# A change to a kernel

A Trainium2 kernel in raw Bass. Each change is traced through the code before it is run; then its result is given, and at the end why.

## The inputs

From the reference program:

~~~python
D_MODEL = 1024
BATCH = 1
SEQ = 256
DEPTH = 1
CHUNK = 64
N_MEM = 256
EPS = 1e-6
NEG_INF = -1e30
N_NORMS = 6
BRANCH_DIM = D_MODEL // 2
N_BRANCH = 3
HEAD_DIM = 64
A_Q_HEADS = BRANCH_DIM // HEAD_DIM
A_KV_HEADS = 2
A_GROUP = A_Q_HEADS // A_KV_HEADS
A_Q_DIM = A_Q_HEADS * HEAD_DIM
A_KV_DIM = A_KV_HEADS * HEAD_DIM
WINDOW = 128
WINDOW_CHUNKS = WINDOW // CHUNK
ATT_BLOCK = 128
SGU_CHUNK = 128
SGU_GROUPS = 4
SGU_DIM = BRANCH_DIM
SGU_GROUP_DIM = SGU_DIM // SGU_GROUPS
POOL_WINDOWS = (2, 4, 8, 16)
POOL_GROUPS = 4
POOL_DIM = BRANCH_DIM
POOL_GROUP_DIM = POOL_DIM // POOL_GROUPS
IN_SIZES = (A_Q_DIM, A_KV_DIM, A_KV_DIM, SGU_DIM, SGU_DIM, POOL_DIM, N_BRANCH * D_MODEL)
IN_DIM = A_Q_DIM + 2 * A_KV_DIM + 2 * SGU_DIM + POOL_DIM + N_BRANCH * D_MODEL
MEM_HEADS = 4
MEM_HEAD_DIM = 128
MEM_DIM = MEM_HEADS * MEM_HEAD_DIM
D_FF = 4 * D_MODEL
DEPTH_2 = 2
N_A = DEPTH_2 // 2
N_B = DEPTH_2 - N_A
N_HEADS = D_MODEL // HEAD_DIM
N_META = 16
BLOCK = 128
CONV_WIDTH = 3
def setup_inputs(seed=0):
    out = dict(first_inputs(seed))
    for name, value in second_inputs(seed + 1).items():
        if name != "x":
            out[name + "_2"] = value
    return out
def setup_inputs(seed=0):
    import zlib
    import numpy as np
    out = dict(_drawn_inputs(seed))
    spreads = {}
    factors = {'attn_sinks': 8.0,
     'norm_mix_g_2': 5.196,
     'norm_ffn_g_2': 4.959,
     'ffn_conv_b_2': 8.0,
     'rw_w1_2': 8.0,
     'rw_w2_2': 8.0,
     'rw_a0_2': 4.356,
     'rw_a1_2': 4.645,
     'rw_a2_2': 4.725,
     'rw_lnx_g_2': 64.0,
     'rw_lnx_b_2': 64.0,
     'kv_norm_g_2': 26.658,
     'final_norm_g_2': 8.082}
    for name, (base, spread) in spreads.items():
        noise = np.random.default_rng([zlib.crc32(name.encode()), seed]).standard_normal(out[name].shape)
        drawn = base * np.exp(spread * noise) if base else spread * noise
        out[name] = __import__('jax').numpy.asarray(drawn.astype(out[name].dtype))
    for name, factor in factors.items():
        out[name] = (out[name] * factor).astype(out[name].dtype)
    return out
~~~

## The kernel

This version passes the check below. Parts that the changes do not touch are left out, as marked.

~~~python
from contextlib import ExitStack
from dataclasses import dataclass
import numpy as np
import concourse.bass as bass
from concourse import mybir
ALU = mybir.AluOpType
ACT = mybir.ActivationFunctionType
F32 = mybir.dt.float32
AX_X = mybir.AxisListType.X
P = 128
D = 1024
KT = D // P
S = 256
META = 16
L = S + META
RING = 8
BLK = 8 * P
# ... lines 18 to 20 left out
GB = 4
# ... lines 22 to 24 left out
F2 = 2816 // P
# ... lines 26 to 32 left out
FIRST = {}
_n = 0
for _name, _count in STREAM:
    FIRST[_name] = _n
    _n += _count
N_BLOCKS = _n
COLS = {}
# ... lines 40 to 44 left out
    COLS[_name] = _n
    _n += _count
N_COLS = _n
# ... lines 48 to 50 left out
def shape_constants():
# ... lines 52 to 73 left out
    back = np.zeros((P, KT, P))
# ... lines 75 to 84 left out
    at, n = {}, 0
    for k, v in parts.items():
        at[k] = (n, n + v.shape[1])
# ... lines 88 to 90 left out
N_CONSTS = CONST_AT["stick_mask"][0]
class Chain:
    def __init__(self, eng, sem):
        self.eng, self.sem, self.n, self.loop = eng, sem, 0, None
    def __call__(self, ins):
        ins.then_inc(self.sem, 1)
# ... lines 97 to 103 left out
class Marks:
    def __init__(self, sem, names):
        self.sem, self.names, self.next = sem, names.split(), 0
    def reach(self, ins, name):
        assert self.names[self.next % len(self.names)] == name, (self.names[self.next], name)
        self.next += 1
        ins.then_inc(self.sem, 1)
    def wait(self, eng, name, it=None):
        n = self.names.index(name) + 1
        eng.wait_ge(self.sem, n if it is None else it * len(self.names) + n)
class Steps:
    def __init__(self, sem, steps):
        self.sem, self.at, n = sem, {}, 0
        for step in steps.split():
            name, count = step.split(":")
            self.at[name], n = n, n + int(count)
    def wait(self, eng, name, n=1):
        eng.wait_ge(self.sem, self.at[name] + n)
@dataclass
class Seven:
    first: int
    t: int
    groups: list
    banks: tuple
    place: dict
    i0: int
    n: int
    off: int
    own: bool
    chained: tuple = ()
    chain0: int = 0
    order: tuple = (1, 6, 7, 4, 5, 2, 3)
    marks: tuple = (6, 4, 2)
    pair0: int = 0
    group0: int = 0
    sums0: int = 0
    def block(self, i, g=0):
        return self.first + 2 * (len(self.groups) * i + g)
    def pair(self, i):
        return self.pair0 + self.nth(i)
    def group(self, i, g):
        return self.group0 + len(self.groups) * self.nth(i) + g
    def pairs(self):
        return self.chained or range(self.i0, self.n)
    def nth(self, i):
        return self.chained.index(i) if self.chained else i - self.i0
    def two_before(self, i):
        return (self.chained[self.nth(i) - 2] if self.nth(i) >= 2 else -1) if self.chained else i - 2
    def turn(self, i):
        return self.nth(i) % 2 if self.chained else i % 2
    def taken(self, i):
        return self.off + 2 * (self.two_before(i) + 1)
class Space:
    def __init__(self, tensor, width):
        self.t, self.width, self.at = tensor, width, 0
# ... lines 159 to 170 left out
def program(nc, stream, x_t, mem_t, meta_t, cols_d, consts_d, sinks_d, ws_t, b_sp, w_pool,
            w1_d, a1_d, g1_d, w2_d, a2_d, g2_d, out_t):
    with ExitStack() as ctx:
        def sem(name):
            return ctx.enter_context(nc.semaphore(name))
        ring = ctx.enter_context(nc.sbuf_tensor("ring", [P, RING, BLK], F32))
        consts = ctx.enter_context(nc.sbuf_tensor("consts", [P, N_CONSTS], F32))
        cols = ctx.enter_context(nc.sbuf_tensor("cols", [P, N_COLS], F32))
        res = ctx.enter_context(nc.sbuf_tensor("res", [P, KT, L], F32))
        small = ctx.enter_context(nc.sbuf_tensor("small", [P, 64], F32))
        rs = ctx.enter_context(nc.sbuf_tensor("rs", [P, L], F32))
        width = (212863 // 4) - (RING * BLK + N_CONSTS + N_COLS + KT * L + 64 + L) - 16
        width -= width % 8
        arena = ctx.enter_context(nc.sbuf_tensor("arena", [P, width], F32))
        ps = ctx.enter_context(nc.psum_tensor("ps", [P, 8, 512], F32))
# ... lines 186 to 193 left out
        def over(a, n):
            return a.unsqueeze(1).to_broadcast([P, n, a.shape[1]])
# ... lines 196 to 251 left out
        used = sem("blocks_used")
# ... lines 253 to 259 left out
        sqd, summed, rooted, normed = sem("squared"), sem("summed"), sem("rooted"), sem("normed")
# ... lines 261 to 277 left out
        stored = sem("stored")
        NORM = {n: i + 1 for i, n in enumerate(
            ["mem", "in", "sgu", "out", "hm", "ym", "hf", "yf",
             "r1", "f1", "kv", "f2", "fin"])}
        T2 = L // 2
        K0 = META - 4
        L2 = L - K0
        def tokens(name):
            return slice(K0 if name in ("sb_q", "sb_o", "ffb_up", "ffb_down", "ffb") else 0, L)
        def compact(buf):
            n = buf.shape[1]
            return buf.rearrange("p n t -> p (n t)")[:, 0:n * L2].rearrange("p (n t) -> p n t", n=n)
        EVEN_FIRST, EVEN_MARKS = (1, 5, 2, 3, 6, 7, 4), (5, 2, 6)
        SPLIT = {1: (0, 0), 6: (0, 1), 7: (1, 0), 4: (1, 1), 5: (2, 0), 2: (2, 1), 3: (3, 0)}
        WIDE = {7: (0, 0), 5: (0, 1), 4: (1, 0), 3: (1, 1), 1: (2, 0), 6: (2, 1), 2: (2, 2)}
        WIDE_UP = {7: (0, 0), 5: (0, 1), 4: (0, 2), 3: (0, 3), 6: (1, 0), 2: (1, 1), 1: (2, 0)}
# ... lines 294 to 300 stand in the diff
        SEVEN, n_pairs, n_groups, n_sums = {}, 0, 0, 0
        for name, y, sums in (("gate", Seven(FIRST["in"] + 6, P, [4], (2, 0), TIGHT, 0, IN_PAIRS, 0, True), 1),
                              ("out", Seven(FIRST["out"], P, [4], (0, 2), TIGHT, 0, 4, GB, True, order=EVEN_FIRST,
                                            marks=EVEN_MARKS), 2),
                              ("mem_k", Seven(FIRST["mem_kv"], P, [4], (4, 6), TIGHT, 0, 2, GB, False, order=EVEN_FIRST,
                                              marks=EVEN_MARKS), 0),
                              ("upq", Seven(FIRST["up"], P, [4], (3, 0), WIDE_UP, UH // 2, FF // 2, -UH, True), 1),
# ... lines 308 to 319 stand in the diff
            n_pairs, n_groups = n_pairs + len(y.pairs()), n_groups + len(y.groups) * len(y.pairs())
            n_sums += sums
        def product_at(y, i, p, more=1):
# ... lines 323 to 327 left out
        products, w_summed, p1_kept, x_summed = sem("products"), sem("weights_summed"), sem("p1_kept"), sem("x_summed")
# ... lines 329 to 331 left out
        two = Space(arena, width)
# ... lines 333 to 343 left out
        two.at = 4 * KT * L
        twa, twa_back, tg1_first, tg0 = two.take(L), two.take(L), two.take(L), s16b
        two.at = lora_at
# ... lines 347 to 354 left out
        two.at = lora_at
# ... lines 356 to 370 left out
        two.at = lora_at + KT * (64 + 64 + 160) + 4 * D + 4 * KT * L
        en = two.take(KT, L)
        dec = two.take(KT, NC)
        two.at = chunk_at
        gram = [two.take(KT, 2, 2 * CH) for _ in range(NC)]
        gram = gram[2:] + gram[:2]
        low = [two.take(KT, 2, CH) for _ in range(2)]
        uv = [two.take(KT, 2, CH) for _ in range(2)]
        rhs_ = two.take(2, KT // 2 * CH)
        states = [two.take(KT, CH) for _ in range(2)]
        tmt = [two.take(KT * CH) for _ in range(NC)]
        two.at = lw_at
        tm = [two.take(KT * CH) for _ in range(2)]
        ysb = [two.take(KT * CH) for _ in range(2)]
        assert two.at <= lw_at + KT * L
        three = Space(arena, width)
        hf = three.take(KT, L)
        sqb = three.take(KT, L)
        cu = three.take(4, L)
        act2 = three.take(F2, L)
# ... lines 391 to 396 stand in the diff
        at += 3 * F2 // 2 * (L // 2)
        WSUM["ffn"] = [arena[:, at + 2048 * n:at + 2048 * (n + 1)].rearrange("p (n k m) -> p n k m", n=4, k=4)
                       for n in range(2)]
        assert at + 4096 <= KT * L * 7 + 4 * L + F2 * L
        act2_at = KT * L * 2 + 4 * L
        act2_4 = arena[:, act2_at:act2_at + F2 * L].rearrange("p (k b t) -> p k b t", k=F2 // 2, b=2)
        at = KT * L * 7 + 4 * L + F2 * L
        QUADS["ffn"] = [arena[:, at + 2 * L * n:at + 2 * L * (n + 1)].rearrange("p (n t) -> p n t", n=4)
                        for n in range(2)]
        uu_of, cu_of, act2_of = [{"ffa": x, "ffb": compact(x)} for x in (uu, cu, act2)]
        SRC = {"down": act_up4, "ffa_down": act2_4,
# ... lines 408 to 410 left out
        at = three.at
# ... lines 412 to 468 left out
        four.at = KT * L
# ... lines 470 to 473 left out
        assert four.at <= KT * L * 2 + 4 * L + F2 * L
        ZC = [0, L2, L2 + L - P]
# ... lines 476 to 481 left out
        for name in ("upq", "rw_r", "rw_k", "rw_v", "lora", "exp_kk", "exp_rk", "rw_o", "ffa_up", "ffa_down",
                     "sb_k", "sb_v", "sb_q", "sb_o", "ffb_up", "ffb_down"):
            ev[name] = sem("ev_" + name)
        ld_l = sem("ld_lora")
        mixed, mix_part, gated = sem("mixed"), sem("mixed_slices"), sem("gated")
        lora_mm, head_mm = sem("lora_mm"), sem("head_mm")
# ... lines 488 to 494 stand in the diff
        y_dve = Steps(sem("y_dve"), "gated_a:4 gated_b:1")
        TA, TB = META + CH * (NC - 2), CH
        PART_A, PART_B = slice(0, TA), slice(TA, L)
# ... lines 498 to 500 left out
        assert head_at + 2 * P <= width
# ... lines 502 to 537 left out
        ffc, ffs, ffm = sem("conv_tap"), sem("conv_silu"), sem("conv_product")
        res_sq, res_scaled, sq_added = sem("res_squared"), sem("res_scaled"), sem("squares_added")
        conv_done = sem("conv_summed")
        hq_scaled, final = sem("queries_scaled"), sem("final_slices")
        k_z, k_vt, k_vk, k_soft, k_zr, k_l1, k_l, k_sfx, k_arg, k_w, k_o, k_od = [
# ... lines 543 to 561 stand in the diff
                if i < 3:
                    pe.wait_ge(sq_part, i + 1)
                else:
                    pe.wait_ge(sqd, 4)
# ... lines 566 to 576 left out
            pool2.wait(pe, "wa_scaled")
# ... lines 578 to 584 left out
            pe.wait_ge(rooted, 9)
# ... lines 586 to 636 left out
            pool2.wait(pe, "g2_filled")
# ... lines 638 to 697 left out
            def total_of(i, bank):
                pe.wait_ge(sq_added, i + 1)
                at = slice(K0 if i >= 2 else 0, L)
                mm(gps(bank, L - at.start), const("mean"), sqb[:, 0, at], True, False)
                if i == 3:
                    pe.wait_ge(res_sq, 8 * i + 7)
                    mm(gps(bank, L - at.start), const("mean"), sqb[:, 6, at], False, False)
                pe.wait_ge(res_sq, 8 * i + 8)
                mm(gps(bank, L - at.start), const("mean"), sqb[:, 7, at], False, True).then_inc(summed, 1)
            def ffn(name, i, before):
                up, down = name + "_up", name + "_down"
                pe.sem_inc(ev[up], GB)
                pe.wait_ge(ev[before], GB + 6)
                for m in range(F2):
                    if m in CHAINED:
                        if m == 3:
                            pe.wait_ge(rooted, 10 + i)
                        seven_products(pe, mm, up, only=m)
                        continue
                    for s in (2 * m, 2 * m + 1):
# ... lines 718 to 721 left out
                        elif m:
                            pe.wait_ge(ev[up], GB + s - (3 if m - 1 in CHAINED else 1))
                        for k in range(KT):
                            if s == 0:
                                pe.wait_ge(res_scaled, 8 * i + k + 1)
                            at = tokens(name)
                            last = mm(gps(3 + 4 * (s % 2), L - at.start), ring[:, b % RING, k * P:(k + 1) * P],
# ... lines 729 to 735 stand in the diff
            pe.wait_ge(ev["ffa_up"], GB + 2 * F2)
            pe.sem_inc(ev["sb_k"], GB)
            pe.wait_ge(ev["ffa_down"], 6)
            tiles("sb_k", FIRST["sb_k"], 2, hf, L, bank0=4, norm=lambda k: pe.wait_ge(res_scaled, 8 + k + 1),
                  after=lambda: total_of(1, 7))
# ... lines 741 to 751 left out
            tiles("sb_o", FIRST["sb_o"], 2, compact(oT), L2)
            seven_products(pe, mm, "sb_o")
            ffn("ffb", 2, "sb_o")
            total_of(3, 4)
        def seven_products(pe, mm, name, second=None, only=None, within=None, ahead=None):
            y = SEVEN[name]
            scaled = bool(y.chained) and only >= SCALED_FROM
            b11, b12, b21, b22 = x_quarters(name, scaled)
            t1, t2, t3, t4 = x_summed_quarters(name, scaled)
            x_of = {1: b11, 2: b21, 3: b22, 4: t4, 5: t1, 6: t2, 7: t3}
# ... lines 762 to 768 stand in the diff
                if second and i == y.i0 + 1:
                    second()
                for g, n in enumerate(y.groups):
# ... lines 772 to 779 left out
                    if i == y.i0 and not ahead:
                        pe.wait_ge(x_summed, y.sums0 + {"down": g + 1, "ffa_down": 2 * g + 2, "ffb_down": 2 * g + 2,
# ... lines 782 to 809 left out
        def keep_first_product(act, name, i):
            y = SEVEN[name]
            act.wait_ge(products, 3 * y.pair(i) + (3 if y.place[2][0] == y.place[1][0] and not y.chained else 1))
# ... lines 813 to 815 left out
        def keep_fifth_product(act, name, i):
            y = SEVEN[name]
            act.wait_ge(products, 3 * y.pair(i) + 2)
            nc.scalar.copy(QUADS[name][y.turn(i)][:, 3, 0:y.t], product_at(y, i, 5)).then_inc(partial_kept, 1)
        def keep_partial_sum(act, name, i, n):
            y = SEVEN[name]
            if n == 2:
                act.wait_ge(products, 3 * y.pair(i) + 3)
            else:
                act.wait_ge(used, y.block(i + 1))
            nc.scalar.copy(QUADS[name][y.turn(i)][:, n - 1, 0:y.t], product_at(y, i, 1)).then_inc(partial_kept, 1)
# ... lines 827 to 843 left out
        def x_sums(link, tt, name, at=slice(None), scaled=False, count=True):
            b11, b12, b21, b22 = [x[:, at, :] for x in x_quarters(name, scaled)]
            t1, t2, t3, t4 = [x[:, at, :] for x in x_summed_quarters(name, scaled)]
            link(tt(t1, b12, b11, ALU.subtract))
            link(tt(t2, b22, t1, ALU.subtract))
            tt(t3, b22, b12, ALU.subtract)
            last = tt(t4, b21, t2, ALU.subtract)
            if count:
                last.then_inc(x_summed, 1)
        def seven_vector(dve, tt, name, quads, then=None, ready=1):
# ... lines 854 to 863 left out
        def chunk_tensor(pe, mm, value):
# ... lines 865 to 878 left out
            def grams(c):
                for hq in range(2):
                    if c == 0 and hq == 0:
                        pe.wait_ge(scan_fed, 1)
                    if c:
                        pe.wait_ge(gram_masked, 4 * (c - 1) + 2 * hq + 2)
# ... lines 885 to 1187 left out
        def second_scalar(act, link, f, root):
# ... lines 1189 to 1209 left out
            def lora_kept(j, bank):
                act.wait_ge(lora_mm, j + 1)
                if j < 16:
                    n = j // 2
                    ins = f((bb if j % 2 else lw)[:, n, :], gps(bank), ACT.Sigmoid, bias=col("a0" if j % 2 else "w0", n))
                else:
                    ins = cp(gg[:, j - 16, :], gps(bank))
                ins.then_inc(ev["lora"], 1)
# ... lines 1218 to 1222 left out
            for i in range(4):
                if i == 3:
# ... lines 1225 to 1227 left out
                    f(en, cum, ACT.Exp, scale=-1.0).then_inc(decays_up, 1)
# ... lines 1229 to 1266 left out
            ffn_scalar(act, f, root, "ffb", 1, 12)
            nc.scalar.preload_act_table_set("natural_log_exp_and_others")
            residual_scalar(act, f, "ffb_down", ("fin_g", 0), seven=0)
            root(4, slice(0, L2), which=13)
        def residual_scalar(act, f, name, gain, seven):
            for j in range(KT):
                if j % 2 == 0 and j >= 2 * seven:
                    keep_first_product(act, name, j // 2)
                act.wait_ge(ev[name], SEVEN[name].off + j + 1)
                at = tokens(name)
# ... lines 1277 to 1302 stand in the diff
                if c < NC - 1:
                    act.wait_ge(turned, 2 * c + 1)
                    if c >= 2:
                        act.wait_ge(p_ready, c - 1)
                    for n in range(2):
                        src = ps[:, 6 + n, :].rearrange("p (q a j) -> p q a j", q=KT // 2, a=2)
                        dst = low[c % 2][:, 4 * n:4 * n + 4, :, :]
                        if c:
                            ins = cp(dst, src)
                        else:
                            ins = f(dst, src, ACT.Copy, scale=const("meta_rows")[:, 0:1])
                        ins.then_inc(low_copied, 1)
# ... lines 1315 to 1320 left out
            def keep(c, m=1):
                li = LEVELS.index(m) + 1 if m > 1 else 0
                act.wait_ge(u_ready[c % 2], past(c, 1) + li + 1)
                part = (lambda x: x) if c else first_half
                cp(part(tm[c % 2]), part(ps[:, 2 * (c % 2), :])).then_inc(t_kept[c % 2], 1)
# ... lines 1326 to 1343 left out
            def inverse(name, bank, part, t):
                y_pe.wait(act, "sum_" + name)
                link(f(s16a[:, part], ps[:, bank, 0:t], ACT.Ln, bias=gn_eps_c, scale=1.0 / 64))
                f(s16a[:, part], s16a[:, part], ACT.Exp, scale=-0.5).then_inc(y_act.sem, 1)
# ... lines 1348 to 1398 left out
        def stick_scalar(act, f, t):
            if t < KT:
# ... lines 1401 to 1406 left out
                f(e, e, ACT.Exp, scale=-1.0).then_inc(k_soft, 1)
# ... lines 1408 to 1412 left out
        def second_vector(dve, link, v, tt, stt, ts, inverse_root, take):
# ... lines 1414 to 1471 left out
            for q in range(KT):
                ins = v.tensor_tensor_scan(cum[:, q, :], const("scan"), lw[:, q, :], 0.0, ALU.mult, ALU.add)
# ... lines 1474 to 1520 left out
            def gate(name, src, part, ns):
                tt(kkn[:, ns, part], src, gg[:, ns, part], ALU.mult).then_inc(y_dve.sem, 1)
# ... lines 1523 to 1549 left out
            def quads_to_res(name, i, which, queries=False):
# ... lines 1551 to 1556 left out
                def add_squares(j):
                    dve.wait_ge(res_sq, 8 * which + j)
# ... lines 1559 to 1589 left out
            def quads_scaled(name, i, dst):
# ... lines 1591 to 1603 left out
                tt(dst, dst, over(rs[:, at], 2), ALU.mult).then_inc(ev[name], 2)
# ... lines 1605 to 1625 left out
            dve.wait_ge(res_scaled, 8 * 1)
# ... lines 1627 to 1631 left out
            dve.wait_ge(res_scaled, 8 * 2)
            x_sums(link, tt, "sb_k")
            inverse_root(11)
            for j in range(2):
                dve.wait_ge(used, FIRST["sb_k"] + j + 1)
                tt(kT[:, j, :], gps(4 + j), rs[:, 0:L], ALU.mult).then_inc(ev["sb_k"], 1)
# ... lines 1638 to 1645 left out
            for t in range(KT + 2):
                stick_vector(dve, t, tt, stt, ts, cpv)
            dve.wait_ge(k_od, KT)
            x_sums(link, tt, "sb_o")
# ... lines 1650 to 1652 left out
            weight_sums(dve, tt, "ffb_up", 1, 0)
            dve.wait_ge(res_scaled, 8 * 3)
            x_sums(link, tt, "ffb_up")
            inverse_root(12)
            ffn_vector(dve, link, tt, stt, "ffb", 1, quads_chained)
# ... lines 1658 to 1672 stand in the diff
                else:
                    for s in (2 * m, 2 * m + 1):
                        dve.wait_ge(used, b + s + 1)
                        tt(uu[:, s % 4, :], gps(3 + 4 * (s % 2), width), rs[:, 0:width], ALU.mult).then_inc(ev[up], 1)
                if m + 2 in CHAINED:
                    weight_sums(dve, tt, up, m + 2, 0)
                if m == 2:
                    for j in range(4):
                        last = tt(hf_scaled[name][:, 2 * j:2 * j + 2, :], hf[:, 2 * j:2 * j + 2, tokens(name)],
                                  over(rs[:, 0:width], 2), ALU.mult)
                    link(last)
                if m == 4:
# ... lines 1685 to 1707 stand in the diff
            ident = over(const("ident64"), KT)
            def blocks_of_row(x):
                return x.rearrange("p (q j) -> p q j", q=KT)
            def grams(c):
                for hq in range(2):
                    dve.wait_ge(gram_ready, 2 * c + hq + 1)
                    for p in range(2):
                        tt(gram[c][:, 4 * hq:4 * hq + 4, p, :],
                           ps[:, 4 + 2 * hq + p, :].rearrange("p (q j) -> p q j", q=4),
                           over(const("causal" if c else "causal0"), 4), ALU.mult).then_inc(gram_masked, 1)
# ... lines 1718 to 1840 left out
        def stick_vector(dve, t, tt, stt, ts, cpv):
# ... lines 1842 to 1851 left out
            if t >= 2:
                dve.wait_ge(k_o, t - 1)
                cpv(compact(oT)[:, t - 2, :], ps[:, 6, 0:L2]).then_inc(k_od, 1)
            if t < KT:
                dve.wait_ge(used, value_block(t) + 1)
                tt(vT[:, t, :], ps[:, 3 - t % 2, 0:L], rs[:, 0:L], ALU.mult).then_inc(ev["sb_v"], 1)
# ... lines 1858 to 1864 left out
            if t < KT:
                dve.wait_ge(k_soft, 3 * t + 3)
                dve.wait_ge(k_l1, t + 1)
                stt(out=ll[b], in0=ll[b], scalar=-1.0, in1=e, op0=ALU.mult, op1=ALU.subtract).then_inc(k_l, 1)
        block = ctx.enter_context(nc.Block())
        @block.sync
        def _(sp):
            gains = COLS["g_norm"] + 8
            sp.dma_start(cols[:, 0:gains], cols_d[:, 0:gains]).then_inc(ld_gains, 16)
            sp.dma_start(ring[:, 0, :], stream[0]).then_inc(landed[0], 16)
            sp.dma_start(merged[:, 6:8, :], x_t[:, 6:8, :]).then_inc(ld_x[3], 16)
            sp.dma_start(cols[:, gains:], cols_d[:, gains:]).then_inc(ld_cols, 16)
            for b in range(1, RING):
                sp.dma_start(ring[:, b, :], stream[b]).then_inc(landed[b], 16)
            def in_order(b0, b1):
                turns = (b1 - b0) // RING
                with sp.Fori(0, turns) as i:
                    for b in range(b0, b0 + RING):
                        sp.wait_ge(used, i * RING + (b - RING + 1))
                        sp.dma_start(ring[:, b % RING, :], stream[bass.ds(i * RING + b, 1)].rearrange(
                            "o p c -> p (o c)")).then_inc(landed[b % RING], 16)
                for b in range(b0 + turns * RING, b1):
                    sp.wait_ge(used, b - RING + 1)
                    sp.dma_start(ring[:, b % RING, :], stream[b]).then_inc(landed[b % RING], 16)
            def in_pairs(name):
                y = SEVEN[name]
                per = len(y.groups)
                for i in range(4):
                    for g in range(per):
                        for r in range(2):
                            b = y.block(i, g) + r
                            sp.wait_ge(used, b - RING + 1)
                            sp.dma_start(ring[:, b % RING, :], stream[y.first + per * (2 * i + r) + g]
                                         ).then_inc(landed[b % RING], 16)
            def queries_ahead_of_values():
                order = [FIRST[name] + j for name in ("sb_q", "sb_v") for j in range(KT)]
                for b, src in enumerate(order, FIRST["sb_v"]):
                    sp.wait_ge(used, b - RING + 1)
                    sp.dma_start(ring[:, b % RING, :], stream[src]).then_inc(landed[b % RING], 16)
# ... lines 1904 to 1915 left out
        def _(pe):
# ... lines 1917 to 1966 left out
            for i in range(IN_PAIRS):
# ... lines 1968 to 1974 left out
                if i == 3:
                    pe.wait_ge(rooted, 2)
# ... lines 1977 to 1997 left out
            pe.wait_ge(rooted, 3)
# ... lines 1999 to 2026 left out
            def values(c, k, probs, first, last):
                for kv in range(2):
                    r = slice(64 * kv, 64 * kv + 64)
                    ins = mm(ps[r, 6 + c, :], vtok[:, k, r], probs[:, 4 * kv:4 * kv + 4, :], first, last)
# ... lines 2031 to 2058 left out
            def out_ready(p):
                if p == 1:
                    pe.wait_ge(merged_done, 1)
                elif p == 5:
                    pe.wait_ge(x_summed, SEVEN["out"].sums0 + 1)
                elif p == 2:
                    pe.wait_ge(merged_done, 2)
                elif p == 6:
                    pe.wait_ge(x_summed, SEVEN["out"].sums0 + 2)
# ... lines 2068 to 2079 left out
            pe.wait_ge(rooted, 4)
# ... lines 2081 to 2104 left out
            pe.wait_ge(rooted, 5)
# ... lines 2106 to 2173 left out
            def total_hf():
                pe.wait_ge(rooted, 7)
# ... lines 2176 to 2193 left out
                    last = mm(ps[:, 6, 0:S], const("mean"), sq[:, k, :], k == 0, k == KT - 1)
                return last
            for i in range(4):
# ... lines 2197 to 2203 stand in the diff
        def _(act):
            link = Chain(act, act_chain)
            f = nc.scalar.activation
            def root(bank, at, scale=1.0, which=0):
                act.wait_ge(summed, which)
                link(f(rs[:, at], ps[:, bank, 0:at.stop - at.start], ACT.Ln, bias=eps_c, scale=scale))
                f(rs[:, at], rs[:, at], ACT.Exp, scale=-0.5).then_inc(rooted, 1)
# ... lines 2211 to 2226 left out
            for j in range(4, 6):
                act.wait_ge(used, b + j + 1)
                f(qkv[:, j, :], ps[:, j % GB, 0:S], ACT.Copy).then_inc(ev["qkvs"], 1)
# ... lines 2230 to 2268 left out
            for g in range(4):
                last = f(yc[:, g, :], ps[:, 2 + g // 2, (g % 2) * S:(g % 2 + 1) * S], ACT.Copy,
                         scale=col("pool_scale", g))
# ... lines 2272 to 2277 left out
            def squares_of_y(j0, j1):
                for j in range(j0, j1):
                    if j % 2 == 0:
                        keep_first_product(act, "down", j // 2)
                    act.wait_ge(ev["down"], j + 1)
# ... lines 2283 to 2289 left out
            def squares_of_out(i):
                act.wait_ge(ev["out"], GB + 2 * i + 2)
                for j in (2 * i, 2 * i + 1):
                    square(sq[:, j, :], y1[:, j, :])
                    tail_act.wait(act, "out", 2 * j + 1)
                    f(y1[:, j, :], y1[:, j, :], ACT.Copy, scale=col("g_norm", 8 + j)).then_inc(tail_act.sem, 1)
# ... lines 2296 to 2302 left out
            for i in range(4):
                tail_dve.wait(act, "res_out", i + 1)
                for k in (2 * i, 2 * i + 1):
                    f(h[:, k, :], xr[:, k, :], ACT.Copy, scale=col("g_norm", 16 + k)).then_inc(tail_act.sem, 1)
# ... lines 2307 to 2310 left out
            for e in range(8):
                act.wait_ge(mm_m, e // 4 + 1)
                ins = f(msc[:, e, :], ps[:, 4 + e // 2, (e % 2) * 256:(e % 2) * 256 + 256], ACT.Exp,
                        bias=small[:, 16 + e:17 + e], scale=128 ** -0.5, accum_out=small[:, 24 + e:25 + e])
                ins.then_inc(mm_p, 1)
# ... lines 2316 to 2332 left out
            def scaled_hf(hh):
                for k in range(KT):
                    tail_dve.wait(act, ("res_ym0", "res_ym1")[hh], k // 4 + 1)
                    f(h[:, k, HALVES[hh]], xr[:, k, HALVES[hh]], ACT.Copy,
                      scale=col("g_norm", 32 + k)).then_inc(tail_act.sem, 1)
# ... lines 2338 to 2356 left out
            for i in range(UH // 2, FF // 2):
                keep_first_product(act, "upq", i)
                if i == UH // 2 + 1:
                    tail_pe.wait(act, "hf_summed")
                    link(f(rs2, ps[:, 7, 0:S], ACT.Ln, bias=eps_c))
                    f(rs2, rs2, ACT.Exp, scale=-1.0).then_inc(tail_act.sem, 1)
# ... lines 2363 to 2372 left out
        def _(dve):
            link = Chain(dve, dve_chain)
            v = nc.vector
            tt, stt, ts = v.tensor_tensor, v.scalar_tensor_tensor, v.tensor_scalar
            def inverse_root(which):
                dve.wait_ge(rooted, which)
# ... lines 2379 to 2393 left out
            for i in range(1, 4):
                tail_act.wait(dve, "x_squared", i + 1)
                ins = tt(sq[:, 0:2, :], sq[:, 0:2, :], sq[:, 2 * i:2 * i + 2, :], ALU.add)
                if i < 3:
                    link(ins)
                else:
                    ins.then_inc(arms_dve.sem, 1)
# ... lines 2401 to 2403 left out
            for i in range(4):
                c = slice(2 * i, 2 * i + 2)
                tt(h[:, c, :], hu[:, c, :], over(rs[:, 0:S], 2), ALU.mult).then_inc(norm_part if i < 3 else normed, 1)
# ... lines 2407 to 2410 left out
            for j in range(4):
                dve.wait_ge(used, FIRST["in"] + j + 1)
                tt(qkv[:, j, :], ps[:, 4 + j, 0:S], rs[:, 0:S], ALU.mult).then_inc(ev["qfirst"], 1)
# ... lines 2414 to 2491 left out
            for c in range(2):
                part = yb[:, :, c * P:(c + 1) * P]
# ... lines 2494 to 2496 left out
                ins = tt(part, part, su[:, :, c * P:(c + 1) * P], ALU.mult)
# ... lines 2498 to 2502 left out
            for at, u in enumerate(ARMS):
# ... lines 2504 to 2511 left out
                else:
                    tt(tmp[:, br, :], g, src, ALU.mult).then_inc(ev["branch"], 1)
                    dve.wait_ge(ev["branch"], GB + at + 1)
                    ins = tt(merged[:, n, :], merged[:, n, :], tmp[:, br, :], ALU.add)
                    if at in (20, 23):
                        ins.then_inc(merged_done, 1)
# ... lines 2518 to 2528 left out
                elif at == 20:
# ... lines 2530 to 2532 left out
                    tt(t1, b12, b11, ALU.subtract).then_inc(x_summed, 1)
            dve.wait_ge(x_summed, SEVEN["out"].sums0 + 1)
# ... lines 2535 to 2537 left out
            tt(t4, b21, t2, ALU.subtract).then_inc(x_summed, 1)
# ... lines 2539 to 2582 left out
            for j in range(4):
                tail_pe.wait(dve, "queries", j + 1)
                tt(qm[:, j, :], ps[:, j, 0:S], rs[:, 0:S], ALU.mult).then_inc(ev["mem_q"], 1)
# ... lines 2586 to 2592 left out
            for c in range(2):
# ... lines 2594 to 2596 left out
                part = msc[:, 4 * c:4 * c + 4, :]
                tt(part, part, tot.unsqueeze(2).to_broadcast([P, 4, 2 * P]), ALU.mult).then_inc(mm_n, 1)
# ... lines 2599 to 2616 left out
            def residual_ym(hh):
                r = rs[:, HALVES[hh]]
                tail_act.wait(dve, ("ym_scaled0", "ym_scaled1")[hh])
                dve.wait_ge(rooted, 6 + hh)
# ... lines 2621 to 2642 left out
            def quads_squared(i):
# ... lines 2644 to 2656 left out
                stt(out=dst, in0=quarters, scalar=0.0, in1=quarters, op0=ALU.max, op1=ALU.mult).then_inc(up_sq, 1)
# ... lines 2658 to 2691 left out
        def _(pool):
# ... lines 2693 to 2695 left out
            for n in (4, 2, 1):
                ins = g.tensor_tensor(y1[:, 0:n, :], y1[:, 0:n, :], y1[:, n:2 * n, :], ALU.add)
                if n > 1:
                    link(ins)
                else:
                    ins.then_inc(mem_added, 1)
# ... lines 2702 to 2709 left out
            for k in range(4):
# ... lines 2711 to 2713 left out
                ins = g.tensor_tensor(pcp[:, k, META:L], src[:, k, META:L], pcp[:, k, META:L], ALU.subtract)
                if k < 3:
                    link(ins)
                else:
                    ins.then_inc(pl_w, 1)
            pool.wait_ge(ld_l, 16 * 7)
            pool.wait_ge(ev["down"], 2)
# ... lines 2721 to 2723 left out
            for n, which in enumerate((1, 4)):
                at = COLS["rw_mix"] + 8 * which
                back, now = small[:, 16 + 16 * n:24 + 16 * n], small[:, 24 + 16 * n:32 + 16 * n]
                link(g.tensor_tensor(back, gain, cols[:, at:at + KT], ALU.mult))
                link(g.tensor_tensor(now, gain, back, ALU.subtract))
            for n in range(2):
                half = slice(64 * n, 64 * n + 64)
                back, now = [small[:, 16 + 16 * n + x:24 + 16 * n + x].unsqueeze(2).to_broadcast([P, KT, 64])
                             for x in (0, 8)]
                link(g.tensor_tensor(wa_back[:, :, half], wa_now[:, :, half], back, ALU.mult))
                ins = g.tensor_tensor(wa_now[:, :, half], wa_now[:, :, half], now, ALU.mult)
                if n == 0:
                    link(ins)
                else:
                    pool2.reach(ins, "wa_scaled")
# ... lines 2739 to 2747 stand in the diff
    b = w.reshape(kt, P, n // P, P).transpose(2, 1, 0, 3)
    return b.reshape(n // P, P, kt * P)
def deep_blocks(w, per):
# ... lines 2751 to 2759 left out
def kernel(**a):
# ... lines 2761 to 2772 left out
    both = lambda w: w.reshape(*w.shape[:-1], 2, F2, P).swapaxes(-3, -2).reshape(w.shape)
# ... lines 2774 to 2787 left out
    cols = np.concatenate(columns(
# ... lines 2789 to 2793 left out
    ins = {
# ... lines 2795 to 2806 left out
    out = nc.dram_tensor("out_t", (P, KT, S), F32, kind="ExternalOutput").ap()
# ... lines 2808 to 2811 left out
~~~

## The check

Each version is built for the chip and then run in the instruction-level simulator with its race detector on. The run must end, and the outputs must be finite and agree with the reference within bounds. A version can fail by a data race, a semaphore race, a deadlock, NaN or inf, wrong values, a read of memory that it has not written, or a refusal by the build. The simulator fills memory that was never written with NaN and refuses most reads of bytes that still belong to an earlier tile. The race detector takes semaphore waits and drains, with what follows from them, as order. Queue order serves between TensorE's matmuls and transposes, except in the row-tile case below; on another engine it does not order a compute instruction's write after an earlier compute instruction's read, whatever the distance. It also counts as data races, when nothing orders them, two engines on one PSUM bank and 32-partition quadrant, reads included; two matmuls from different row tiles of one tiling mode into one bank and quadrant; and two Pool instructions in which different Q7 cores both read or both write the same 16 partitions, the cores being counted from each operand's start partition. A wait on an engine's compute instruction covers its earlier compute instructions. Most reads of SBUF or PSUM bytes last written under another tensor's name are refused, padding included.

## Change 1, to the kernel above

~~~diff
--- before.py
+++ after.py
@@ -294,7 +294,7 @@
         CHAIN_ORDER = (4, 1, 5, 2, 6, 3, 7)
         CHAIN = {2: (0, 0), 5: (1, 0), 3: (1, 0), 4: (2, 0), 1: (2, 1), 6: (2, 1), 7: (2, 1)}
         SCALED_FROM = 6
-        CHAINED = (1, 3, 5) + tuple(range(SCALED_FROM, F2))
+        CHAINED = (1, 3) + tuple(range(4, F2))
         TIGHT = {7: (0, 0), 5: (0, 1), 4: (0, 2), 3: (0, 3), 6: (1, 0), 2: (1, 1), 1: (1, 2)}
         ARM_PAIRS, GATES = 6, 12
         IN_PAIRS = ARM_PAIRS + GATES
@@ -308,12 +308,12 @@
                               ("down", Seven(FIRST["down"], P, [4] * 4, (4, 0), SPLIT, 0, 4, 0, True), 4),
                               ("rw_k", Seven(FIRST["rw_k"], T2, [4], (0, 4), WIDE, 0, 4, GB, True), 1),
                               ("rw_o", Seven(FIRST["rw_o"], T2, [4], (0, 4), SPLIT, 1, 4, GB, True), 1),
-                              ("ffa_up", Seven(FIRST["ffa_up"], T2, [4], (0, 4), CHAIN, 1, F2, GB, True, CHAINED), 2),
+                              ("ffa_up", Seven(FIRST["ffa_up"], T2, [4], (4, 0), CHAIN, 1, F2, GB, True, CHAINED), 2),
                               ("ffa_down", Seven(FIRST["ffa_down"], T2, [4, 4, 3], (4, 0), SPLIT, 0, 4, 0, True), 6),
                               ("sb_k", Seven(FIRST["sb_k"], T2, [4], (4, 0), WIDE, 1, 4, GB, True), 1),
                               ("sb_q", Seven(FIRST["sb_v"], L2 // 2, [4], (4, 0), WIDE, 0, 4, GB, False), 2),
                               ("sb_o", Seven(FIRST["sb_o"], L2 // 2, [4], (0, 4), SPLIT, 1, 4, GB, True), 1),
-                              ("ffb_up", Seven(FIRST["ffb_up"], L2 // 2, [4], (0, 4), CHAIN, 1, F2, GB, True, CHAINED, len(CHAINED)), 2),
+                              ("ffb_up", Seven(FIRST["ffb_up"], L2 // 2, [4], (4, 0), CHAIN, 1, F2, GB, True, CHAINED, len(CHAINED)), 2),
                               ("ffb_down", Seven(FIRST["ffb_down"], L2 // 2, [4, 4, 3], (4, 0), SPLIT, 0, 4, 0, True), 6)):
             y.pair0, y.group0, y.sums0 = n_pairs, n_groups, n_sums
             SEVEN[name] = y
@@ -391,6 +391,7 @@
         hq = three.take(KT, L)
         kT, vT, qT, oT = [three.take(KT, L) for _ in range(4)]
         uu = three.take(4, L)
+        taps = hq.rearrange("p (b x s) t -> p b x s t", b=2, x=2)
         at = KT * L * 3 + 4 * L + F2 * L
         XSUM["ffn"] = [arena[:, at + n * F2 // 2 * (L // 2):at + (n + 1) * F2 // 2 * (L // 2)].rearrange(
             "p (k t) -> p k t", k=F2 // 2) for n in range(3)]
@@ -488,7 +489,7 @@
         pe2 = Marks(sem("time_mix_pe"), "wa heads_turned g1_parts g1 kk_sum")
         act2m = Marks(sem("time_mix_act"), "tw heads_kept g1_parts_kept tg tg1 tg1_moved kk_squared kk_root")
         dve2 = Marks(sem("time_mix_dve"), "wa_summed rk kk_floor kkn")
-        pool2 = Marks(sem("time_mix_pool"), "heads_scaled wa_scaled g2_filled final_tiles")
+        pool2 = Marks(sem("time_mix_pool"), "heads_scaled wa_scaled g2_filled")
         y1_sq, hn_raw = sem("y1_squared"), sem("hn_raw")
         y_pe = Steps(sem("y_pe"), "centred_a:4 sum_a:1 spread_a:2 centred_b:1 sum_b:1 spread_b:1")
         y_act = Steps(sem("y_act"), "squared_a:4 inv_a:1 squared_b:1 inv_b:1")
@@ -543,19 +544,10 @@
             sem("stick_" + x) for x in ("z vt vk soft zr l1 l sfx arg w o od").split()]
         def gps(n, w=L):
             return ps[:, n, 0:w]
-        def final_part(tt, n):
-            part = hf[:, n, META:L]
-            return tt(part, part, over(rs[:, META - K0:L2], n.stop - n.start), ALU.mult)
         def second_sync(sp):
-            def store(n):
-                sp.dma_start(out_t[:, n, :], hf[:, n, META:L]).then_inc(stored, 16)
-            for i in range(2):
+            for i in range(4):
                 sp.wait_ge(final, i + 1)
-                store(slice(3 + 2 * i, 5 + 2 * i))
-            pool2.wait(sp, "final_tiles")
-            store(slice(0, 3))
-            sp.wait_ge(final, 3)
-            store(slice(7, 8))
+                sp.dma_start(out_t[:, 2 * i:2 * i + 2, :], hf[:, 2 * i:2 * i + 2, META:L]).then_inc(stored, 16)
             sp.wait_ge(stored, 16 * 4)
         def second_tensor(pe, mm, tiles, total):
             def squares_at(i):
@@ -729,7 +721,7 @@
                                       hf[:, k, at], k == 0, k == KT - 1)
                         last.then_inc(used, 1)
                         if s == 0:
-                            total_of(i, 4)
+                            total_of(i, 0)
                 pe.wait_ge(ev[up], GB + 2 * F2 - 2)
                 seven_products(pe, mm, down, lambda: pe.wait_ge(ev[up], GB + 2 * F2))
             ffn("ffa", 0, "rw_o")
@@ -762,7 +754,7 @@
             order_of = CHAIN_ORDER if y.chained else y.order
             lead, end = [{y.place[p][0]: p for p in order} for order in (order_of[::-1], order_of)]
             if scaled and only == SCALED_FROM:
-                pe.wait_ge(x_summed, y.sums0 + 3)
+                pe.wait_ge(x_summed, y.sums0 + 2)
             for i in y.pairs() if only is None else (only,):
                 if y.taken(i) > 0:
                     pe.wait_ge(ev[name], y.taken(i))
@@ -1277,26 +1269,37 @@
                 f(sqb[:, j, at], res[:, j, at], ACT.Square).then_inc(res_sq, 1)
                 f(hf[:, j, at], res[:, j, at], ACT.Copy, scale=col(gain[0], gain[1] + j)).then_inc(res_scaled, 1)
         def ffn_scalar(act, f, root, name, layer, which):
-            root(4, slice(0, L - tokens(name).start), which=which)
+            root(0, slice(0, L - tokens(name).start), which=which)
             uu, cu = uu_of[name], cu_of[name]
             wc = COLS["conv_w"] + layer * 3 * 2 * F2 + 2 * 2 * F2
             bc = COLS["conv_b"] + layer * 2 * F2
             m0 = layer * (2 + F2)
+            width = L - tokens(name).start
+            def tap(m, s, back):
+                w = wc - back * 2 * F2 + s
+                f(taps[:, m % 2, 2 - back, s % 2, back:width], uu[:, s % 4, 0:width - back], ACT.Copy,
+                  scale=cols[:, w:w + 1]).then_inc(ffc, 1)
             for m in range(F2):
-                if m + 1 in CHAINED:
+                chained = m + 1 in CHAINED
+                if chained:
                     keep_first_product(act, name + "_up", m + 1)
-                    keep_fifth_product(act, name + "_up", m + 1)
                 for s in (2 * m, 2 * m + 1):
                     act.wait_ge(ev[name + "_up"], GB + s + 1)
                     act.wait_ge(ffm, m0 + m + 1)
                     f(cu[:, s % 4, :], uu[:, s % 4, :], ACT.Identity, scale=cols[:, wc + s:wc + s + 1],
                       bias=cols[:, bc + s:bc + s + 1]).then_inc(ffc, 1)
-                if m + 1 in CHAINED:
+                if chained:
+                    keep_fifth_product(act, name + "_up", m + 1)
+                tap(m, 2 * m, 1)
+                tap(m, 2 * m + 1, 1)
+                if chained:
                     keep_partial_sum(act, name + "_up", m + 1, 2)
-                act.wait_ge(conv_done, layer * 2 * F2 + 2 * m + 1)
+                tap(m, 2 * m, 2)
+                tap(m, 2 * m + 1, 2)
+                if chained:
+                    keep_partial_sum(act, name + "_up", m + 1, 3)
+                act.wait_ge(conv_done, layer * 2 * F2 + 2 * m + 2)
                 f(cu[:, (2 * m) % 4, :], cu[:, (2 * m) % 4, :], ACT.Silu).then_inc(ffs, 1)
-                if m + 1 in CHAINED:
-                    keep_partial_sum(act, name + "_up", m + 1, 3)
         def chunk_scalar(act, link, last_value):
             f, cp = nc.scalar.activation, nc.scalar.copy
             def turn(c):
@@ -1658,15 +1661,22 @@
             seven_vector(dve, tt, "ffb_down", lambda i: quads_to_res("ffb_down", i, 3), ready=2)
             inverse_root(13)
             dve.wait_ge(res_scaled, 8 * 4)
-            for n in (slice(3, 5), slice(5, 7), slice(7, 8)):
-                final_part(tt, n).then_inc(final, 1)
+            for i in range(4):
+                part = hf[:, 2 * i:2 * i + 2, META:L]
+                tt(part, part, over(rs[:, META - K0:L2], 2), ALU.mult).then_inc(final, 1)
         def ffn_vector(dve, link, tt, stt, name, layer, quads_chained):
             b = FIRST[name + "_up"]
             width = L - tokens(name).start
             uu, cu, act2 = uu_of[name], cu_of[name], act2_of[name]
-            wc = COLS["conv_w"] + layer * 3 * 2 * F2
             dve.sem_inc(ffm, 2)
             up, down = name + "_up", name + "_down"
+            def gated_pair(m):
+                dve.wait_ge(conv_done, layer * 2 * F2 + 2 * m + 2)
+                dve.wait_ge(ffs, layer * F2 + m + 1)
+                tt(act2[:, m, :], cu[:, (2 * m) % 4, :], cu[:, (2 * m + 1) % 4, :], ALU.mult).then_inc(ffm, 1)
+                if m % 2:
+                    dve.wait_ge(ffm, layer * (2 + F2) + 2 + m + 1)
+                    x_sums(link, tt, down, slice(m // 2, m // 2 + 1), count=m % 4 == 3 or m == F2 - 1)
             for m in range(F2):
                 if m in CHAINED:
                     quads_chained(up, m, uu[:, (2 * m) % 4:(2 * m) % 4 + 2, :])
@@ -1685,23 +1695,17 @@
                     x_sums(link, tt, up, scaled=True)
                 if m >= F2 - 2:
                     weight_sums(dve, tt, down, 0, m - F2 + 2)
-                for s in (2 * m, 2 * m + 1):
-                    dve.wait_ge(ffc, layer * 2 * F2 + s + 1)
-                    for back, tap in ((1, 1), (2, 0)):
-                        at = wc + tap * 2 * F2 + s
-                        c = cu[:, s % 4, back:width]
-                        ins = stt(out=c, in0=uu[:, s % 4, 0:width - back], scalar=cols[:, at:at + 1], in1=c, op0=ALU.mult,
-                                  op1=ALU.add)
-                        if back == 1:
-                            link(ins)
-                        else:
-                            ins.then_inc(conv_done, 1)
-                dve.wait_ge(conv_done, layer * 2 * F2 + 2 * m + 2)
-                dve.wait_ge(ffs, layer * F2 + m + 1)
-                tt(act2[:, m, :], cu[:, (2 * m) % 4, :], cu[:, (2 * m + 1) % 4, :], ALU.mult).then_inc(ffm, 1)
-                if m % 2:
-                    dve.wait_ge(ffm, layer * (2 + F2) + 2 + m + 1)
-                    x_sums(link, tt, down, slice(m // 2, m // 2 + 1), count=m % 4 == 3 or m == F2 - 1)
+                if m:
+                    gated_pair(m - 1)
+                for back, made in ((1, 4), (2, 6)):
+                    dve.wait_ge(ffc, 6 * (layer * F2 + m) + made)
+                    c = cu[:, (2 * m) % 4:(2 * m) % 4 + 2, back:width]
+                    ins = tt(c, c, taps[:, m % 2, 2 - back, :, back:width], ALU.add)
+                    if back == 1:
+                        link(ins)
+                    else:
+                        ins.then_inc(conv_done, 2)
+            gated_pair(F2 - 1)
         def chunk_vector(dve, link, v, tt, cpv, gate_a, bonus):
             def blocks(bank):
                 return ps[:, bank, :].rearrange("p (q j) -> p q j", q=KT)
@@ -2197,7 +2201,7 @@
                 seven_products(pe, mm, "down", lambda: pe.wait_ge(ev["upq"], FF - UH), only=i,
                                within=(lambda: total_yf(range(2))) if i == 3 else None)
             total_yf(range(6, 8)).then_inc(summed, 1)
-            for _ in range(8):
+            for _ in range(6):
                 mm(ps[:, 7, L:512], const("ones"), consts[:, 0:512 - L])
             second_tensor(pe, mm, tiles, total)
         @block.scalar
@@ -2739,9 +2743,6 @@
             pool2.wait(pool, "wa_scaled")
             link(g.memset(g2t[32:64, :], 0.0))
             pool2.reach(g.memset(g2t[64:P, :], 0.0), "g2_filled")
-            pool.wait_ge(rooted, 13)
-            pool.wait_ge(res_scaled, 8 * 3 + 3)
-            pool2.reach(final_part(g.tensor_tensor, slice(0, 3)), "final_tiles")
 def blocks_of(w):
     k, n = w.shape
     kt = k // P
~~~

### Trace

1. Hunks in order.
 - CHAINED gains pair 4: (1,3,4,...,21), 20 entries where there were 19 (F2 = 22).
 - `ffa_up` and `ffb_up` swap banks (0,4) to (4,0).
 - `taps` is an 8-tile view of `hq`.
 - `pool2` loses "final_tiles".
 - The final stores become four two-tile DMAs.
 - `total_of(i, 0)` and `root(0, ...)` move the mean square from bank 4 to bank 0.
 - The wait for scaled sums goes from `sums0 + 3` to `sums0 + 2`.
 - ACT makes the conv taps (`ffc` 6 per m) and keeps partials at other points.
 - The final scaling is all on DVE.
 - `ffn_vector` adds taps and gates one m late.
 - Dummy matmuls go from 8 to 6, and the Pool final part is removed.

2. Bank parity at the end of up. nth(21) = 19 is odd, so `banks[1]` = 0 and pair 21 sits in banks 0-2; nth(20) = 18 puts pair 20 in 4-6. `ffa_down` starts in 4-7 after `ev[up] >= GB + 2*F2 - 2`, which covers m = 20, and its second pair waits for `GB + 2*F2`. The longer tuple and the swap cancel.

3. Bank parity at the start. Does pair 1, now in banks 4-6, meet `rw_o` pair 3, which used 4-7? The entry wait `GB + 6` covers pairs 0-2 only. Before pair 1, however, PE runs `total_of`, which waits `res_sq >= 8*i + 8`. ACT's last square waits `ev[rw_o] >= GB + 8`, so DVE has finished reading pair 3. `sb_o` gives the same chain for ffb.

4. Total in bank 0. `rw_o` and `sb_o` pair 2 lay in 0-3 and are released by `GB + 6`. ACT then reads bank 0 in `root`. The next PE write of bank 0 is pair 3, behind `if m == 3: pe.wait_ge(rooted, 10 + i)`. The unchained tiles use banks 3 and 7, outside CHAIN's offsets 0-2, so no bank is shared in that interval.

5. `taken`. Pair 4: two_before = 1, wait GB+4, so m = 1 is done (same banks). Pair 5: two_before = 3, wait GB+8. Pair 6: two_before = 4, GB+10. QUADS slots follow the same parity; ACT's keep waits for `products`, which follow `taken`.

6. Scaled sums count. Previously the down sums of m = 3 came before the scaled ones of m = 4, hence +3. Now iteration 4 runs `x_sums(link, tt, up, scaled=True)` before `gated_pair(3)`. The order is unscaled +1, scaled +2, down's first +3. The later down counts (m = 7, 11, 15, 19, 21) end at +8, matching 2 + 6. Pair 4 uses unscaled sums, as old pair 5 did.

7. Weight sums. Iteration 2 now makes pair 4's, after pair 1 was consumed by `quads_chained`. Blocks 8 and 9 need blocks 0 and 1 of the ring used, and m = 0 is past. Iteration 3 makes pair 5's after pair 3. The slot choice is in lines left out. Alternation by the running group number still gives down's group 0 (20) the parity of pair 20 (18).

8. `ffc` counts. Per m: 2 identities, 2 taps back 1, 2 taps back 2. DVE waits `6*(layer*F2 + m) + 4`, then `+ 6`. First: 4, 6. m = 10: 64, 66. Last of layer 0: 130, 132; layer 1 starts at 136. All ACT increments are in issue order on one FIFO.

9. Tap arithmetic. Back 1 uses column `wc - 2*F2 + s` with `wc` at tap 2, so tap 1; back 2 gives tap 0, as removed. Destination `[back:width]` takes `uu[0:width-back]`. The DVE add reads exactly the written columns, both operands [P, 2, width-back]; `hq` holds 8 tiles, split 2x2x2. In ffb width is 260 in rows of 272. Copy with a column scale already appears on ACT.

10. Can ACT overwrite taps still being read? Slot m%2 was read by DVE at m-2. ACT passed `conv_done >= ... + 2*(m-1) + 2` before iteration m. Closed for every m >= 2.

11. uu reuse. DVE rewrites `uu` slots of m at m+2; by then it waited `ffc` for all six ACT instructions of m. QUADS["ffn"] starts at the offset of `uu`, and ACT writes it in down. ACT's final `conv_done` wait follows DVE's wait for 132, so ACT's own reads are complete.

12. cu reuse. ACT waits `ffm >= m0 + m + 1`: two seeds plus m-1 gates, i.e. gate m-2 finished. This gate also guards the odd cu slot. In `gated_pair`, DVE waits `conv_done` and `ffs` before reading. Silu now waits both halves, 2m+2, matching `then_inc(conv_done, 2)`.

13. Deadlock? DVE iteration m needs ACT's keeps of pair m, made in ACT iteration m-1. That iteration needs `ev` for m-1, gate m-3, and PE's pair m. DVE supplied those in iterations m-1 and m-2. Silu m-1 comes after partial 3 of m but needs only conv m-1. DVE's gate m-1 comes after quads m, so no cycle. m = 2 has no keeps. The trailing `gated_pair(F2 - 1)` needs silu 21 only.

14. Keep order on `partial_kept` remains fifth, partial 2, partial 3; PE's numbered waits keep their meaning although ACT work sits between.

15. `hq` bytes. In ffa the taps follow `ev[ffa_up]`, hence PE's end of the rw phase. In ffb the sb_q readers precede PE's ffb products. The later query writes come during `ffa_down`, whose last sums follow the last conv add. Where `hf_scaled` and the scaled sums lie is in left-out lines; a clash with `hq` cannot be settled from the print.

16. Final part. DVE waits rooted 13 (`inverse_root(13)`) and `res_scaled` 32, writes four pairs, each bumping `final`; sync waits 1..4 and then 64 on `stored`. rs[4:260] gives 256 columns. No printed wait on "final_tiles" remains, and the remaining Marks indices 1-3 are unchanged.

17. The dummy matmuls write unread columns of bank 7, and `mm` there increments nothing printed; two fewer only alter PE warmth.

18. Weighing: every changed count and parity closes. The riskiest new access is ACT's write of `taps` over `hq`, closed within the loop by the `conv_done` wait; the hidden placement of `hf_scaled` is the remaining doubt. The forecast is a pass.

Verdict before the run: it passes the check (chance of passing: 85 in 100).

### Result

The version passed the check.

## Why change 1 passed

A near version failed with a data race:

~~~text
PsumBankConflict: PSUM bank conflict (core 0): DVE READ(ps) and the earlier PE WRITE(ps) both use PSUM bank 4, partitions 0-31, and nothing orders them: the earlier instruction is PE instruction #4548 and engine DVE is only synchronized with PE instructions through #4546.
Prior Instruction I-6197 :  PE Matmult out=[dt.float32@ps_set+2048:[[4096, 128], [1, 136]]] in=[dt.float32@arena_set+5984:[[38696, 128], [1, 136]], dt.float32@ring_set+3328:[[8192, 128], [1, 128]]] start_tensor_calc=False stop_tensor_calc=False tile_size=(128, 128) tile_position=(0, 0) 
[cut]
~~~

From that version to this one (the hunks that bear on the fault; one other is left out):

~~~diff
--- before.py
+++ after.py
@@ -309,10 +309,10 @@
                               ("rw_k", Seven(FIRST["rw_k"], T2, [4], (0, 4), WIDE, 0, 4, GB, True), 1),
                               ("rw_o", Seven(FIRST["rw_o"], T2, [4], (0, 4), SPLIT, 1, 4, GB, True), 1),
-                              ("ffa_up", Seven(FIRST["ffa_up"], T2, [4], (0, 4), CHAIN, 1, F2, GB, True, CHAINED), 2),
+                              ("ffa_up", Seven(FIRST["ffa_up"], T2, [4], (4, 0), CHAIN, 1, F2, GB, True, CHAINED), 2),
                               ("ffa_down", Seven(FIRST["ffa_down"], T2, [4, 4, 3], (4, 0), SPLIT, 0, 4, 0, True), 6),
                               ("sb_k", Seven(FIRST["sb_k"], T2, [4], (4, 0), WIDE, 1, 4, GB, True), 1),
                               ("sb_q", Seven(FIRST["sb_v"], L2 // 2, [4], (4, 0), WIDE, 0, 4, GB, False), 2),
                               ("sb_o", Seven(FIRST["sb_o"], L2 // 2, [4], (0, 4), SPLIT, 1, 4, GB, True), 1),
-                              ("ffb_up", Seven(FIRST["ffb_up"], L2 // 2, [4], (0, 4), CHAIN, 1, F2, GB, True, CHAINED, len(CHAINED)), 2),
+                              ("ffb_up", Seven(FIRST["ffb_up"], L2 // 2, [4], (4, 0), CHAIN, 1, F2, GB, True, CHAINED, len(CHAINED)), 2),
                               ("ffb_down", Seven(FIRST["ffb_down"], L2 // 2, [4, 4, 3], (4, 0), SPLIT, 0, 4, 0, True), 6)):
             y.pair0, y.group0, y.sums0 = n_pairs, n_groups, n_sums
@@ -722,5 +722,5 @@
                         last.then_inc(used, 1)
                         if s == 0:
-                            total_of(i, 4)
+                            total_of(i, 0)
                 pe.wait_ge(ev[up], GB + 2 * F2 - 2)
                 seven_products(pe, mm, down, lambda: pe.wait_ge(ev[up], GB + 2 * F2))
@@ -1270,5 +1270,5 @@
                 f(hf[:, j, at], res[:, j, at], ACT.Copy, scale=col(gain[0], gain[1] + j)).then_inc(res_scaled, 1)
         def ffn_scalar(act, f, root, name, layer, which):
-            root(4, slice(0, L - tokens(name).start), which=which)
+            root(0, slice(0, L - tokens(name).start), which=which)
             uu, cu = uu_of[name], cu_of[name]
             wc = COLS["conv_w"] + layer * 3 * 2 * F2 + 2 * 2 * F2
~~~

The parity of `CHAINED` is the weak point. `turn(i)` is `nth(i) % 2`. The tuple grew from 19 to 20 entries, so pair 21 moved from `nth` 18 to `nth` 19 and now takes `banks[1]`. `ffa_down` starts in bank 4 after only `ev[up], GB + 2 * F2 - 2`, which covers m = 20. The wait for `GB + 2 * F2` comes at its second pair.

The near version kept `(0, 4)` for `ffa_up`, so pair 21 sat in bank 4. Its message fits exactly. The output is `ps_set+2048`, which is 4 × 512, or bank 4. The width of 136 is `T2`. The input `arena_set+5984` is `act2_at` 5440 plus 544, which is row k = 1 of `act2_4`, so the write belongs to the start of `ffa_down`. The DVE read is likely pair 21's evacuation, since the message does not name its operands.

`(4, 0)` puts pair 21 back in banks 0-2, as in the passing kernel. Pair 1 then lands in bank 4, so `total_of(i, 0)` and `root(0, ...)` move the mean square out of its way. Pair 3, the next writer of bank 0, waits for `rooted, 10 + i`.

The message gives the deciding rule: two engines on one bank and quadrant need an order. The Trainium skill's PSUM page says the same and reports the collision as a hardware error.

The trace in hindsight. The forecast was right. Step 2 decided it: 20 entries make nth(21) = 19, and the swapped banks cancel that against a wait reaching only m = 20. Steps 3 and 4 close the swap's own risks at entry, for pair 1 and for the total. The counts in steps 5, 6 and 8 recompute as written: GB+4, GB+8, GB+10; +8; 130, 132, 136. Step 7 rested on left-out lines for its slot choice, and step 15 left `hf_scaled` open. The pass settles both for the simulator only. No chip run is shown.

To carry over. When a tuple that alternates PSUM banks changes length, recompute the last pair's banks against the next phase's first banks and its entry wait. If the bank order is swapped, check the first pair and any sum placed beside it too.
